# Hybrid attention and convolution block with expert-choice mixture of experts

A Trainium2 kernel in Tile, and a series of changes to it. Each change is traced through the code, then its result is given.

The kernel normalises 528 tokens, projects them, runs four differential-attention heads beside a gated three-tap convolution, and adds the output projection to the input to form `R`. The products use a float32r high part and low part of each operand, and `slot` interleaves the projections with the attention steps. The router then scores every token for 16 experts, VectorE picks the best 66 tokens for each expert, and `gather` fetches their rows from `hn2_d`. Expert weights stream through raw tiles of 8 KiB per partition taken in turn from four pools; TensorE forms the gate, up and down products, and one-hot matmuls bring the rows back into `acc`, which receives the final norm. Semaphores follow from the tracked reads and writes of each tile, a tile waits for a slot of its tag, and the `manual_schedule` blocks keep the written order.

## The kernel

This version passes the check below.

~~~python
import math
from contextlib import ExitStack
import numpy as np
import concourse.bass as bass
import concourse.tile as tile
from concourse import mybir
from concourse._compat import with_exitstack
F32 = mybir.dt.float32
FR = mybir.dt.float32r
I32 = mybir.dt.int32
U32 = mybir.dt.uint32
AF = mybir.ActivationFunctionType
ALU = mybir.AluOpType
AX = mybir.AxisListType
PSUM = bass.MemoryType.PSUM
P = 128
D = 1024
DC = D // P
L = 528
NMETA = 16
HALF = L // 2
NH = 4
HD = 64
NE = 16
CAP = 66
DFF = 2048
EPS = 1e-6
LAM_INIT = 0.8 - 0.6 * math.exp(-0.3 * 0)
TW = 112
T0 = [0, 112, 224, 336, 416]
NT = 5
KEEP = 32
GA, GB = 224, 304
U0 = [16, 144, 272, 400, 0]
RING = (6, 6, 3, 5)
GR = (0, 32, 34)
NRAW = sum(RING)
def halves(ap):
    return ap.rearrange("p (a b) -> p a b", a=2)
def f32(ap):
    return ap.bitcast(F32)
@with_exitstack
def block_kernel(ctx: ExitStack, tc: tile.TileContext, x, meta, mix_g, w_in, conv_w, lq1, lk1, lq2,
                 lk2, sub_g, w_out, ffn_g, w_router, w_gate, w_up, w_down, fin_g, rope, out):
    nc = tc.nc
    hn2_d = nc.dram_tensor("hn2_rows", (L, D), F32, kind="Internal").ap()
    const = ctx.enter_context(tc.tile_pool(name="const", bufs=1))
    psx = ctx.enter_context(ExitStack())
    ps = psx.enter_context(tc.tile_pool(name="ps", bufs=1, space=PSUM))
    def psum(tag, bufs):
        return ps.tile([P, 2 * 512], F32, name=tag, tag=tag, bufs=bufs)
    def pj():
        return psum("pj", 2)
    def sc():
        return psum("sc", 1)
    def tr():
        return psum("tr", 1)
    def two(ap):
        return ap.rearrange("p (a b) -> p a b", a=2)[:, :, :HALF]
    order = ctx.enter_context(ExitStack())
    order.enter_context(tc.manual_schedule())
    hraw = ctx.enter_context(tc.tile_pool(name="hraw", bufs=RING[2]))
    early = ExitStack()
    xp = early.enter_context(tc.tile_pool(name="xp", bufs=8))
    mixc = early.enter_context(tc.tile_pool(name="mixc", bufs=8))
    cvp = early.enter_context(tc.tile_pool(name="cvp", bufs=1))
    late = ExitStack()
    mixa = late.enter_context(tc.tile_pool(name="mixa", bufs=8, side="right"))
    xlp = late.enter_context(tc.tile_pool(name="xlp", bufs=8, side="right"))
    whl = late.enter_context(tc.tile_pool(name="whl", bufs=2, side="right"))
    att = ExitStack()
    rot = att.enter_context(tc.tile_pool(name="rot", bufs=1))
    vp = att.enter_context(tc.tile_pool(name="vp", bufs=1))
    ap_ = att.enter_context(tc.tile_pool(name="ap", bufs=1))
    rpp = att.enter_context(tc.tile_pool(name="rpp", bufs=1))
    smp = att.enter_context(tc.tile_pool(name="smp", bufs=3))
    stk = att.enter_context(tc.tile_pool(name="stk", bufs=12))
    pp = att.enter_context(tc.tile_pool(name="pp", bufs=1))
    rows = [(meta, NMETA, 0), (x[0, 0:128], 128, 16), (x[0, 128:256], 128, 144), (x[0, 256:384], 128, 272),
            (x[0, 384:496], 112, 400), (x[0, 496:512], NMETA, 512)]
    xrow = [[], []]
    def load_x(hf):
        for src, n, c0 in rows:
            t = stk.tile([P, L], F32, name="stk", tag="stk")
            nc.sync.dma_start(t[:n, :512], src[:, hf * 512:(hf + 1) * 512])
            xrow[hf].append((t, n, c0))
    def col_load(name, src, n):
        t = const.tile([P, n], F32, name=name)
        nc.sync.dma_start(t, src.rearrange("(c p) -> p c", p=P))
        return t
    load_x(0)
    gmix = col_load("gmix", mix_g[0], DC)
    rp = rot.tile([P, 2, L], F32, name="rp")
    jp = smp.tile([P, P], I32, name="jp", bufs=1)
    nc.gpsimd.iota(jp, pattern=[[1, P]], base=0, channel_multiplier=-1)
    ident = const.tile([P, P], F32, name="ident")
    nc.vector.tensor_scalar(ident, jp, 0.0, None, op0=ALU.is_equal)
    ones = const.tile([P, 1], F32, name="ones")
    nc.vector.memset(ones, 1.0)
    eps = const.tile([P, 1], F32, name="eps")
    nc.vector.memset(eps, EPS)
    mhalf = const.tile([P, 6], F32, name="mhalf")
    nc.vector.memset(mhalf, -0.5)
    gq = const.tile([P, DC], F32, name="gq")
    nc.vector.tensor_scalar(gq, gmix, HD ** -0.5, None, op0=ALU.mult)
    def rsqrt(dst, ssum, n):
        nc.vector.tensor_scalar(dst, ssum, 1.0 / n, EPS, op0=ALU.mult, op1=ALU.add)
        nc.gpsimd.tensor_tensor(dst, dst, mhalf[:dst.shape[0], :dst.shape[1]], op=ALU.pow)
    gsub = const.tile([P, 1], F32, name="gsub")
    lam4 = smp.tile([P, 4, HD], F32, name="lam4", bufs=1)
    nlam = const.tile([P, 1], F32, name="nlam")
    cw = const.tile([P, 3, NH], F32, name="cw")
    gffn = const.tile([P, DC], F32, name="gffn")
    wr = xlp.tile([P, DC, NE], F32, name="wr", bufs=1)
    def const_loads():
        nc.sync.dma_start(gsub, sub_g[0].rearrange("(c p) -> p c", p=P))
        for i, a in enumerate((lq1, lk1, lq2, lk2)):
            nc.sync.dma_start(lam4[:, i], bass.AP(tensor=a.tensor, offset=a.offset, ap=[[0, P], [1, HD]]))
    def lam_consts():
        nc.vector.tensor_scalar(gsub, gsub, 1.0 - LAM_INIT, None, op0=ALU.mult)
        nc.vector.tensor_tensor(lam4[:, 0::2], lam4[:, 0::2], lam4[:, 1::2], op=ALU.mult)
        lsum = const.tile([P, 2], F32, name="lsum")
        nc.vector.reduce_sum(lsum, lam4[:, 0::2], axis=AX.X)
        nc.scalar.activation(lsum, lsum, AF.Exp)
        nc.vector.tensor_tensor(nlam, lsum[:, 1:2], lsum[:, 0:1], op=ALU.subtract)
        nc.vector.tensor_scalar(nlam, nlam, -LAM_INIT, None, op0=ALU.add)
    def late_loads():
        for j in range(3):
            nc.sync.dma_start(cw[:, j], conv_w[0, j].rearrange("(c p) -> p c", p=P))
        nc.sync.dma_start(gffn, ffn_g[0].rearrange("(c p) -> p c", p=P))
        nc.sync.dma_start(wr, w_router[0].rearrange("(c p) e -> p c e", p=P))
    def wr_gain():
        nc.gpsimd.tensor_tensor(wr, wr, gffn[:, :, None].to_broadcast([P, DC, NE]), op=ALU.mult)
    XH, XL = [], []
    def x_turn(pts, cs):
        for t, n, c0 in xrow[cs[0] // 4]:
            for c in cs:
                nc.tensor.transpose(pts[c][:, c0:c0 + n], t[:n, (c % 4) * P:(c % 4 + 1) * P], ident[:n, :n])
    def x_split(pts, cs):
        for c in cs:
            xh = xp.tile([P, L], FR, name="xh", tag="xh")
            nc.scalar.copy(xh, pts[c][:, :L])
            xl = xlp.tile([P, L], FR, name="xl", tag="xl")
            nc.vector.tensor_tensor(xl, pts[c][:, :L], f32(xh), op=ALU.subtract)
            XH.append(xh)
            XL.append(xl)
    rb = rot.tile([P, L], F32, name="rb")
    rb2 = rot.tile([P, L], F32, name="rb2")
    rt = const.tile([P, NT], F32, name="rt")
    ss = const.tile([P, 2, 6], F32, name="ss")
    nc.vector.memset(ss, 1.0)
    def squares(hf):
        for i, (t, n, _) in enumerate(xrow[hf]):
            if i % 2:
                junk = mixa.tile([P, 512], F32, name="mx", tag="mx")
                nc.vector.scalar_tensor_tensor(junk[:n], t[:n, :512], 1.0, t[:n, :512], op0=ALU.mult,
                                               op1=ALU.mult, accum_out=ss[:n, hf, i:i + 1])
            else:
                junk = mixc.tile([P, 512], F32, name="mx", tag="mx")
                nc.scalar.activation(junk[:n], t[:n, :512], AF.Square, accum_out=ss[:n, hf, i:i + 1])
    rrow = const.tile([P, 6], F32, name="rrow")
    def inv_rms1():
        nc.vector.tensor_tensor(rrow, ss[:, 0], ss[:, 1], op=ALU.add)
        rsqrt(rrow, rrow, D)
    def inv_rms2():
        pr = sc()
        for i, (_, n, c0) in enumerate(xrow[0]):
            nc.tensor.matmul(pr[:, c0:c0 + n], rrow[:n, i:i + 1].to_broadcast([n, P]), ident[:n, :n],
                             start=True, stop=True)
        nc.vector.tensor_copy(rb, pr[:, :L])
        for a in range(2):
            nc.vector.tensor_tensor(rp[:, a], rp[:, a], rb, op=ALU.mult)
        nc.gpsimd.tensor_tensor(rb2, rb, rb, op=ALU.mult)
    def inv_rms3():
        pr2 = tr()
        for t in range(NT):
            nc.tensor.transpose(pr2[:TW, t * P:(t + 1) * P], rb[:, T0[t]:T0[t] + TW], ident)
        nc.vector.tensor_copy(rt[:TW], pr2.rearrange("p (t k) -> p t k", k=P)[:TW, 0:NT, 0])
    HS = (slice(0, HALF), slice(HALF, L))
    def split(src, shape):
        hi = whl.tile(shape, FR, name="wh", tag="wh")
        nc.scalar.copy(hi, src)
        lo = whl.tile(shape, FR, name="wl", tag="wl")
        nc.vector.tensor_tensor(lo, src, f32(hi), op=ALU.subtract)
        return hi, lo
    class Cols:
        raws = 1
        def __init__(self, c0, g):
            self.c0, self.g = c0, g
        def load(self, half):
            t = half().rearrange("p (c f) -> p c f", c=DC)
            nc.sync.dma_start(t, w_in[0, :, self.c0:self.c0 + P].rearrange("(c p) f -> p c f", p=P))
            self.t = t
        def gain(self):
            nc.gpsimd.tensor_tensor(self.t, self.t, self.g[:, :, None].to_broadcast([P, DC, P]), op=ALU.mult)
        def split(self):
            self.hl = split(self.t, [P, DC, P])
        def split_scaled(self):
            hi = whl.tile([P, DC, P], FR, name="wh", tag="wh")
            lo = whl.tile([P, DC, P], FR, name="wl", tag="wl")
            for c in range(DC):
                nc.scalar.activation(hi[:, c], self.t[:, c], AF.Copy, scale=self.g[:, c:c + 1])
            for c in range(DC):
                nc.vector.scalar_tensor_tensor(lo[:, c], self.t[:, c], self.g[:, c:c + 1], f32(hi[:, c]),
                                               op0=ALU.mult, op1=ALU.subtract)
            self.hl = hi, lo
        def mm(self, part):
            hi, lo = self.hl
            if part == 0:
                self.o = pj()
            o = self.o
            for c in range(4 * part, 4 * part + 4):
                for n, (a, b) in enumerate(((lo, XH[c]), (hi, XL[c]), (hi, XH[c]))):
                    for hf in range(2):
                        nc.tensor.matmul(o[:, hf * 512:hf * 512 + HALF], a[:, c], b[:, HS[hf]],
                                         start=c == 0 and n == 0, stop=c == DC - 1 and n == 2)
            return [] if part == 0 else [self.done(two(o))]
    class Outs:
        raws = 1
        def __init__(self, m0, c0, done):
            self.m0, self.c0, self.done = m0, c0, done
        def load(self, half):
            t = half().rearrange("p (c f) -> p c f", c=4)
            nc.sync.dma_start(t, w_out[0, self.m0 * P:(self.m0 + 4) * P, self.c0:self.c0 + 256].rearrange(
                "(c p) f -> p c f", p=P))
            self.t = t
        def gain(self):
            pass
        def split(self):
            self.hl = split(self.t, [P, 4, 256])
        def mm(self, i):
            hi, lo = self.hl
            o = pj()
            for k in range(4):
                m = self.m0 + k
                for n, (a, b) in enumerate(((lo, MH[m]), (hi, ML[m]), (hi, MH[m]))):
                    for hf in range(2):
                        nc.tensor.matmul(o[:, hf * 512:hf * 512 + HALF], a[:, k, i * P:(i + 1) * P],
                                         b[:, HS[hf]], start=k == 0 and n == 0, stop=k == 3 and n == 2)
            return [self.done(two(o), self.c0 // P + i)]
    VW, VH, VL, vraw = [], [], [], []
    def v_load(half):
        for k in range(4):
            t = half().rearrange("p (c f) -> p c f", c=2)
            nc.sync.dma_start(t, w_in[0, k * 256:(k + 1) * 256, SV:SV + 512].rearrange("(c p) f -> p c f", p=P))
            vraw.append(t)
    def v_split(k):
        for c in (2 * k, 2 * k + 1):
            src, g = vraw[k][:, c % 2], gmix[:, c:c + 1]
            hi = mixa.tile([P, 512], FR, name="mx", tag="mx")
            lo = mixc.tile([P, 512], FR, name="mx", tag="mx")
            if c % 2:
                nc.vector.tensor_scalar(hi, src, g, None, op0=ALU.mult)
            else:
                nc.scalar.activation(hi, src, AF.Copy, scale=g)
            nc.vector.scalar_tensor_tensor(lo, src, g, f32(hi), op0=ALU.mult, op1=ALU.subtract)
            VW.append((hi, lo))
    class VTile:
        raws = 0
        def __init__(self, t):
            self.t = t
        def mm(self, part):
            t = self.t
            if part == 0:
                self.o = pj()[:TW, :512]
            o = self.o
            ts = slice(T0[t], T0[t] + TW)
            for c in range(4 * part, 4 * part + 4):
                hi, lo = VW[c]
                for n, (a, b) in enumerate(((XL[c], hi), (XH[c], lo), (XH[c], hi))):
                    nc.tensor.matmul(o, a[:, ts], b, start=c == 0 and n == 0, stop=c == DC - 1 and n == 2)
            return [] if part == 0 else [self.done()]
        def done(self):
            t, o = self.t, self.o
            vh = vp.tile([P, 512], FR, name=f"vh{t}")
            vl = vp.tile([P, 512], FR, name=f"vl{t}")
            nc.scalar.activation(vh[:TW], o, AF.Copy, scale=rt[:TW, t:t + 1])
            nc.vector.scalar_tensor_tensor(vl[:TW], o, rt[:TW, t:t + 1], f32(vh[:TW]), op0=ALU.mult,
                                           op1=ALU.subtract)
            if t == NT - 1:
                nc.vector.memset(f32(vh[:KEEP]), 0.0)
                nc.vector.memset(f32(vl[:KEEP]), 0.0)
            VH.append(vh)
            VL.append(vl)
            yield
    def rotated(o):
        s = rpp.tile([P, L], F32, name="qsw", tag="qsw")
        for b in range(4):
            nc.scalar.copy(halves(s[32 * b:32 * b + 32]), o[32 * (b ^ 1):32 * (b ^ 1) + 32])
        q = rpp.tile([P, L], F32, name="qraw", tag="qraw")
        nc.vector.tensor_tensor(halves(q), o, halves(rp[:, 0]), op=ALU.mult)
        nc.gpsimd.tensor_tensor(s, s, rp[:, 1], op=ALU.mult)
        nc.gpsimd.tensor_tensor(q, q, s, op=ALU.add)
        return q
    LOW, UP = slice(0, 64), slice(64, 128)
    QS, KS = {}, {}
    class QCols(Cols):
        def __init__(self, h):
            super().__init__(SQ + h * P, gq)
            self.h = h
        def done(self, o):
            q = rotated(o)
            yield
            QS[self.h] = [stk.tile([P, L], FR, name="stk", tag="stk") for _ in range(2)]
            for t, own in zip(QS[self.h], (LOW, UP)):
                nc.scalar.copy(t[own], q[own])
            yield
            for t, own, oth in zip(QS[self.h], (LOW, UP), (UP, LOW)):
                nc.vector.tensor_tensor(t[oth], q[own], f32(t[own]), op=ALU.subtract)
            yield
    class KCols(Cols):
        def __init__(self, h):
            super().__init__(SK + h * P, gmix)
            self.h = h
        def done(self, o):
            q = rotated(o)
            yield
            KS[self.h] = [[stk.tile([P, L], FR, name="stk", tag="stk") for _ in range(2)] for _ in range(2)]
            for (hh, _), own, oth in zip(KS[self.h], (LOW, UP), (UP, LOW)):
                nc.scalar.copy(hh[own], q[own])
                nc.scalar.copy(hh[oth], q[own])
            yield
            for (hh, ll), own, oth in zip(KS[self.h], (LOW, UP), (UP, LOW)):
                nc.gpsimd.tensor_tensor(ll[own], q[own], f32(hh[own]), op=ALU.subtract)
                nc.vector.tensor_tensor(ll[oth], q[own], f32(hh[own]), op=ALU.subtract)
            yield
    MH, ML = [None] * DC, [None] * DC
    def mixed(c, src):
        pool = mixa if c < NH else mixc
        MH[c] = pool.tile([P, L], FR, name="mx", tag="mx")
        nc.scalar.copy(MH[c], src)
        ML[c] = pool.tile([P, L], FR, name="mx", tag="mx")
        nc.vector.tensor_tensor(ML[c], src, f32(MH[c]), op=ALU.subtract)
    class Attend:
        def __init__(self, h):
            self.h = h
            self.probs = {}
        def scores(self, t, m):
            Q, K = QS[self.h], KS[self.h]
            qs = slice(T0[t], T0[t] + TW)
            s = sc()
            for n in range(2):
                for hf in range(2):
                    nc.tensor.matmul(s[:TW, hf * 512:hf * 512 + HALF], Q[m][:, qs], K[m][n][:, HS[hf]],
                                     start=n == 0, stop=n == 1)
            self.s2 = two(s)[:TW]
        def exps(self, t, m):
            if m == 0:
                self.st = smp.tile([P, 6], F32, name="st", tag="st")
                self.ex = []
            st = self.st
            nc.vector.tensor_reduce(st[:TW, m:m + 1], self.s2, axis=AX.XY, op=ALU.max, negate=True)
            e = pp.tile([P, L], F32, name=f"p{m}", tag=f"p{m}", bufs=2 - m)
            nc.scalar.activation(halves(e[:TW]), self.s2, AF.Exp, bias=st[:TW, m:m + 1],
                                 accum_out=st[:TW, 2 + m:3 + m])
            self.ex.append(e)
        def combine(self, t):
            st, ex = self.st, self.ex
            nc.vector.reciprocal(st[:TW, 4:6], st[:TW, 2:4])
            nc.vector.tensor_tensor(st[:TW, 5:6], st[:TW, 5:6], nlam[:TW], op=ALU.mult)
            nc.vector.tensor_scalar(ex[0][:TW], ex[0][:TW], st[:TW, 4:5], None, op0=ALU.mult)
            nc.vector.scalar_tensor_tensor(ex[0][:TW], ex[1][:TW], st[:TW, 5:6], ex[0][:TW],
                                           op0=ALU.mult, op1=ALU.add)
            self.probs[t] = ex[0]
        def turn(self, t):
            if t == 0:
                self.aTa = [ap_.tile([P, NT, GA], FR, name=f"aTa{i}", tag=f"aTa{i}") for i in range(2)]
                self.aTb = [ap_.tile([P, NT, GB], FR, name=f"aTb{i}", tag=f"aTb{i}") for i in range(2)]
            p = self.probs.pop(t)
            self.pt = tr().rearrange("p (k q) -> p k q", q=P)
            for k in range(NT):
                nc.tensor.transpose(self.pt[:TW, k, :TW], p[:TW, T0[k]:T0[k] + TW], ident[:TW, :TW])
        def turned(self, t):
            f0 = KEEP if t == NT - 1 else 0
            src = self.pt[:TW, :NT, f0:TW]
            if t < 2:
                dst = [a[:TW, :, t * TW:(t + 1) * TW] for a in self.aTa]
            else:
                b0 = T0[t] + f0 - GA
                dst = [a[:TW, :, b0:b0 + TW - f0] for a in self.aTb]
            nc.scalar.copy(dst[0], src)
            nc.vector.tensor_tensor(dst[1], src, f32(dst[0]), op=ALU.subtract)
        def values(self):
            self.o = o = tr()
            vs = slice(self.h * P, (self.h + 1) * P)
            for (aH, aL), oo in ((self.aTa, o[:, 0:GA]), (self.aTb, o[:, 512:512 + GB])):
                for k in range(NT):
                    for n, (a, b) in enumerate(((VL[k], aH), (VH[k], aL), (VH[k], aH))):
                        nc.tensor.matmul(oo, a[:TW, vs], b[:TW, k], start=k == 0 and n == 0,
                                         stop=k == NT - 1 and n == 2)
        def valued(self):
            self.osb = osb = cvp.tile([P, L], F32, name="osb", tag="osb")
            nc.scalar.copy(osb[:, 0:GA], self.o[:, 0:GA])
            nc.scalar.copy(osb[:, GA:L], self.o[:, 512:512 + GB])
            self.o2 = cvp.tile([P, L], F32, name="o2", tag="o2")
            nc.gpsimd.tensor_tensor(self.o2, osb, osb, op=ALU.mult)
        def sums(self):
            sb = tr()
            for t in range(NT):
                nc.tensor.matmul(sb[:TW, t:t + 1], self.o2[:, T0[t]:T0[t] + TW], ones[:, 0:1],
                                 start=True, stop=True)
            self.sb = sb[:TW, :NT]
        def inverse(self):
            self.ri = ri = smp.tile([P, NT], F32, name="ri", tag="ri", bufs=1)
            rsqrt(ri[:TW], self.sb, P)
        def spread(self):
            self.rb = rb = tr()
            for t in range(NT):
                c0 = T0[t] if t < 2 else 512 + T0[t] - GA
                nc.tensor.matmul(rb[:, c0:c0 + TW], self.ri[:TW, t:t + 1].to_broadcast([TW, P]),
                                 ident[:TW, :TW], start=True, stop=True)
        def normed(self):
            osb = self.osb
            for a, b, c in ((0, GA, 0), (GA, L, 512)):
                nc.vector.scalar_tensor_tensor(osb[:, a:b], osb[:, a:b], gsub, self.rb[:, c:c + b - a],
                                               op0=ALU.mult, op1=ALU.mult)
            yield
            mixed(self.h, osb)
            yield
    CV = {}
    class XCols(Cols):
        def __init__(self, j):
            super().__init__(CX + j * P, gmix)
            self.j = j
        def done(self, o):
            u = cvp.tile([P, L + 2], F32, name="cu", tag="cu")
            nc.scalar.copy(halves(u[:, 1:L + 1]), o)
            nc.gpsimd.memset(u[:, 0:1], 0.0)
            nc.gpsimd.memset(u[:, L + 1:L + 2], 0.0)
            CV[self.j] = u
            yield
    class CCols(Cols):
        def __init__(self, j):
            super().__init__(CC + j * P, gmix)
            self.j = j
        def done(self, o):
            j, u = self.j, CV[self.j]
            nc.vector.tensor_tensor(halves(u[:, 1:L + 1]), halves(u[:, 1:L + 1]), o, op=ALU.mult)
            nc.gpsimd.tensor_tensor(u[:, 1:L + 1], u[:, 1:L + 1], rb2, op=ALU.mult)
            yield
            y = cvp.tile([P, L], F32, name="cy", tag="cy")
            nc.scalar.activation(y, u[:, 1:L + 1], AF.Copy, scale=cw[:, 1, j:j + 1])
            for k in (0, 2):
                nc.vector.scalar_tensor_tensor(y, u[:, k:k + L], cw[:, k, j:j + 1], y, op0=ALU.mult, op1=ALU.add)
            nc.gpsimd.tensor_tensor(y, y, rb, op=ALU.mult)
            CV[j] = y
            yield
    class BCols(Cols):
        def __init__(self, j):
            super().__init__(CB + j * P, gmix)
            self.j = j
        def done(self, o):
            y = CV.pop(self.j)
            nc.vector.tensor_tensor(halves(y), halves(y), o, op=ALU.mult)
            mixed(NH + self.j, y)
            yield
    SQ, SK, SV, CX, CB, CC = (i * 512 for i in range(6))
    R = [None] * DC
    def add_x(o, c):
        s = cvp.tile([P, L + 2 * (c % 2)], F32, name="os", tag=("cy", "cu")[c % 2])[:, :L]
        nc.vector.tensor_tensor(halves(s), o, halves(f32(XL[c])), op=ALU.add)
        R[c] = xlp.tile([P, L], F32, name="xl", tag="xl")
        nc.gpsimd.tensor_tensor(R[c], s, f32(XH[c]), op=ALU.add)
        yield
    units = [QCols(0), KCols(0), VTile(0), VTile(1), QCols(1), KCols(1), VTile(2), VTile(3), VTile(4),
             QCols(2), KCols(2), XCols(0), CCols(0), BCols(0), QCols(3), KCols(3), XCols(1), CCols(1), BCols(1),
             XCols(2), CCols(2), BCols(2), XCols(3), CCols(3), BCols(3)]
    VSLOT = [(0, 1), (1, 0), (1, 1), (2, 0)]
    FIRST = 4
    n_in = len(units)
    units += [Outs(4, c, add_x) for c in range(0, D, 256)]
    last = [Outs(0, c, None) for c in range(0, D, 256)]
    queue_of = [u for u in units if u.raws] + last
    raw_half = [None, 0]
    def half():
        if raw_half[1] % 2 == 0:
            raw_half[0] = hraw.tile([P, 2048], F32, name="raw", tag="raw")
        raw_half[1] += 1
        k = (raw_half[1] - 1) % 2
        return raw_half[0][:, k * 1024:(k + 1) * 1024]
    n_load, n_gain, n_split = [0], [0], [0]
    def loads(n):
        while n_load[0] < min(n, len(queue_of)):
            queue_of[n_load[0]].load(half)
            n_load[0] += 1
    def gains(n):
        while n_gain[0] < min(n, n_load[0]):
            queue_of[n_gain[0]].gain()
            n_gain[0] += 1
    def splits(n):
        while n_split[0] < min(n, len(queue_of)):
            gains(n_split[0] + 1)
            queue_of[n_split[0]].split()
            n_split[0] += 1
    pending = []
    def advance():
        for g in list(pending):
            try:
                next(g)
            except StopIteration:
                pending.remove(g)
    load_x(1)
    loads(2)
    nc.sync.dma_start(rp, rope.rearrange("a p l -> p a l"))
    v_load(half)
    const_loads()
    late_loads()
    pts = {0: tr(), 1: sc(), 2: pj(), 3: pj()}
    x_turn(pts, (0, 1, 2, 3))
    x_split(pts, (0, 1, 2, 3))
    pts = {4: tr(), 5: sc(), 6: pj()}
    x_turn(pts, (4, 5))
    x_turn(pts, (6,))
    x_split(pts, (4, 5))
    queue_of[0].split_scaled()
    n_gain[0] = n_split[0] = 1
    pts[7] = tr()
    x_turn(pts, (7,))
    x_split(pts, (6, 7))
    gains(2)
    squares(0)
    squares(1)
    inv_rms1()
    att_of = [Attend(h) for h in range(NH)]
    used = [0]
    def slot(i):
        u = units[i]
        k = i - FIRST
        if u.raws:
            used[0] += 1
        nxt = used[0] + 1
        cur = (att_of[k // NT], k % NT) if 0 <= k < NH * NT else None
        h1, k1 = divmod(k - NT, NT)
        old = att_of[h1] if 0 <= h1 < NH else None
        for part in range(2):
            if part == 1 and 1 <= k <= NH * NT:
                att_of[(k - 1) // NT].turn((k - 1) % NT)
            if cur:
                cur[0].scores(cur[1], part)
            if part == 0 and old and k1 == 1:
                old.values()
            if part == 0 and old and k1 == 2:
                old.sums()
            if part == 0 and old and k1 == 3:
                old.spread()
            if i == n_in and part == 0:
                advance()
            after = u.mm(part)
            if i == 1 and part == 0:
                inv_rms2()
            if cur:
                cur[0].exps(cur[1], part)
            if part == 0:
                splits(nxt)
            if part == 1 and 1 <= k <= NH * NT:
                att_of[(k - 1) // NT].turned((k - 1) % NT)
            if part == 0 and old and k1 == 1:
                old.valued()
            if part == 0 and old and k1 == 2:
                old.inverse()
            if part == 0 and old and k1 == 3:
                pending.append(old.normed())
            advance()
            if part == 1 and cur:
                cur[0].combine(cur[1])
            if part == 0:
                gains(nxt + 1)
                loads([4, 6][i] if i < 2 else nxt + 4)
            pending.extend(after)
            if (i, part) in VSLOT:
                v_split(VSLOT.index((i, part)))
            if i == 0 and part:
                lam_consts()
            if i == 8 and part:
                wr_gain()
            if i == 1 and part == 0:
                inv_rms3()
    for i in range(len(units)):
        slot(i)
        if i == 0:
            order.close()
    for _ in range(3):
        advance()
    att.close()
    early.close()
    sqp = late.enter_context(tc.tile_pool(name="sqp", bufs=2, side="right", reuse_waits="tile"))
    ring0 = ctx.enter_context(tc.tile_pool(name="ring0", bufs=RING[1], reuse_waits="tile"))
    ring1 = ctx.enter_context(tc.tile_pool(name="ring1", bufs=RING[0], reuse_waits="tile"))
    rings = [(n, p) for n, p in zip(RING, (ring1, ring0, hraw))]
    moe_n = [0]
    def moe_raw():
        i = moe_n[0] % NRAW
        moe_n[0] += 1
        for n, p in rings:
            if i < n:
                return p.tile([P, 2048], F32, name="raw", tag="raw")
            i -= n
    tasks = []
    def gate_up(e):
        return [w[0, e, k * 256:(k + 1) * 256, h * 1024:(h + 1) * 1024].rearrange("(c p) f -> p c f", p=P)
                for h in range(2) for w in (w_gate, w_up) for k in range(4)]
    def down(e):
        for d in range(8):
            rows, cols = slice(d * 256, (d + 1) * 256), slice(0, D)
            if e == NE - 1:
                rows, cols = slice(d % 4 * 512, (d % 4 + 1) * 512), slice(d // 4 * 512, (d // 4 + 1) * 512)
            yield w_down[0, e, rows, cols].rearrange("(c p) f -> p c f", p=P)
    for e in range(NE):
        dn = down(e - 1) if e else None
        for i, t in enumerate(gate_up(e)):
            tasks.append(t)
            if e and i % 2:
                tasks.append(next(dn))
    tasks.extend(down(NE - 1))
    queue = []
    def pump(n, eng=nc.sync):
        while len(queue) < n and tasks:
            t = moe_raw()
            a = tasks.pop(0)
            v = t.rearrange("p (c f) -> p c f", c=a.shape[1])
            if tasks:
                eng.dma_start(v, a)
            else:
                for k in range(2):
                    eng.dma_start(v[:, 2 * k:2 * k + 2], a[:, 2 * k:2 * k + 2])
            queue.append(t)
    pump(RING[0])
    xgp = ctx.enter_context(tc.tile_pool(name="xgp", bufs=1, reuse_waits="tile"))
    accp = ctx.enter_context(tc.tile_pool(name="accp", bufs=1))
    acc = accp.tile([P, 4, D], F32, name="acc")
    rt_p = ctx.enter_context(ExitStack())
    hp = rt_p.enter_context(tc.tile_pool(name="hp", bufs=1, reuse_waits="tile"))
    hm = hp.tile([NMETA, D], F32, name="hm")
    ssum = sqp.tile([P, L], F32, name="ssum", tag="ssum", bufs=1)
    anti = hp.tile([P, CAP], F32, name="anti")
    jq = hp.tile([P, CAP], I32, name="jq")
    nc.gpsimd.iota(jq, pattern=[[1, CAP]], base=1 - CAP, channel_multiplier=1)
    nc.vector.tensor_scalar(anti, jq, 0.0, None, op0=ALU.is_equal)
    jg = hp.tile([P, 3, 32], I32, name="jg")
    for k in range(3):
        nc.gpsimd.iota(jg[:, k], pattern=[[-1, 32]], base=-GR[k], channel_multiplier=1)
    sel = hp.tile([P, 3, 32], F32, name="sel")
    nc.vector.tensor_scalar(sel, jg, 0.0, None, op0=ALU.is_equal)
    nc.vector.memset(sel[:, 2, :64 - GR[2]], 0.0)
    lg = sc()
    for i, u in enumerate(last):
        u.done = lambda o, c: (o, c)
    hT_c, sq_c = {}, []
    lgt = lg[:, :NT * NE].rearrange("p (t e) -> p t e", e=NE)
    def res_pe(c):
        hT = hT_c[c]
        for t in range(NT):
            nc.tensor.matmul(lgt[:, t], hT[:, U0[t]:U0[t] + P], wr[:, c], start=c == 0 and t == 0,
                             stop=c == DC - 1 and t == NT - 1)
        pt = tr()
        for t in range(NT):
            n = P if t < 4 else NMETA
            nc.tensor.transpose(pt[:n, t * P:(t + 1) * P], hT[:, U0[t]:U0[t] + n], ident)
        nc.scalar.copy(acc[:, :, c * P:(c + 1) * P], pt[:, :512].rearrange("p (t k) -> p t k", k=P))
        nc.vector.tensor_copy(hm[:, c * P:(c + 1) * P], pt[:NMETA, 512:640])
    def res_sum(c):
        hT = hT_c[c]
        h2sq = ssum if c == 0 else sqp.tile([P, L], F32, name="sq", tag="sq", bufs=2)
        nc.scalar.activation(h2sq, hT, AF.Square)
        if 0 < c < DC - 1:
            nc.gpsimd.tensor_tensor(ssum, ssum, h2sq, op=ALU.add)
        sq_c[:] = [ssum, h2sq]
    for c in range(DC):
        if c % 2 == 0:
            used[0] += 1
        (o, _), = last[c // 2].mm(c % 2)
        if c:
            res_pe(c - 1)
        if c % 2 == 0:
            splits(used[0] + 1)
        hT = hT_c[c] = R[c]
        nc.vector.tensor_tensor(halves(hT), o, halves(hT), op=ALU.add)
        res_sum(c)
        if c == 0:
            pump(RING[0] + RING[1])
    order2 = ctx.enter_context(ExitStack())
    order2.enter_context(tc.manual_schedule())
    warm = hp.tile([P, 1], F32, name="warm")
    nc.scalar.activation(warm, hT_c[DC - 1][:, 0:1], AF.Exp, scale=0.0)
    res_pe(DC - 1)
    pss = pj()
    for t in range(NT):
        for n, a in enumerate(sq_c):
            nc.tensor.matmul(pss[:, t:t + 1], a[:, U0[t]:U0[t] + P], ones[:, 0:1], start=n == 0, stop=n == 1)
    r2 = hp.tile([P, NT], F32, name="r2")
    rsqrt(r2, pss[:, :NT], D)
    lt = lgt
    af = hp.tile([P, NT, NE], F32, name="af")
    mx = hp.tile([P, NT], F32, name="mx")
    nc.vector.reduce_max(mx, lt, axis=AX.X)
    nc.vector.tensor_tensor(af, lt, mx[:, :, None].to_broadcast([P, NT, NE]), op=ALU.subtract)
    nc.vector.tensor_tensor(af, af, r2[:, :, None].to_broadcast([P, NT, NE]), op=ALU.mult)
    nc.scalar.activation(af, af, AF.Exp)
    pump(NRAW - RING[3])
    late.close()
    ring2 = ctx.enter_context(tc.tile_pool(name="ring2", bufs=RING[3], side="right", reuse_waits="tile"))
    rings.append((RING[3], ring2))
    nc.vector.reduce_sum(mx, af, axis=AX.X)
    nc.vector.reciprocal(mx, mx)
    nc.vector.tensor_tensor(af, af, mx[:, :, None].to_broadcast([P, NT, NE]), op=ALU.mult)
    for t in range(NT):
        if t % 2 == 0:
            hn2 = ring2.tile([P, 2048], F32, name="raw", tag="raw")
        n = P if t < 4 else NMETA
        hn = hn2[:n, (t % 2) * D:(t % 2 + 1) * D]
        nc.scalar.activation(hn, acc[:, t] if t < 4 else hm, AF.Copy, scale=r2[:n, t:t + 1])
        nc.sync.dma_start(hn2_d[U0[t]:U0[t] + n], hn)
    pump(NRAW - RING[3] + 2)
    paf = sc()
    aff = hp.tile([P, HALF], F32, name="aff")
    nc.vector.memset(aff[:48], -1.0)
    for t in range(NT):
        n = P if t < 4 else NMETA
        nc.tensor.transpose(paf[0:NE, t * P:t * P + n], af[:n, t], ident[:n, :n])
    nc.vector.tensor_copy(aff[0:NE, :NMETA], paf[0:NE, 512:528])
    nc.vector.tensor_copy(aff[0:NE, NMETA:], paf[0:NE, :HALF - NMETA])
    nc.vector.tensor_copy(aff[32:32 + NE], paf[0:NE, HALF - NMETA:512])
    NR = (CAP + 7) // 8
    vals = hp.tile([P, NR * 8], F32, name="vals")
    idxu = hp.tile([P, NR * 8], U32, name="idxu")
    for k in range(NR):
        ks = slice(k * 8, k * 8 + 8)
        nc.vector.max(vals[:48, ks], aff[:48])
        nc.vector.max_index(idxu[:48, ks], vals[:48, ks], aff[:48])
        if k < NR - 1:
            nc.vector.match_replace(aff[:48], vals[:48, ks], aff[:48], -1.0)
    idxf = hp.tile([P, NR * 8], F32, name="idxf")
    nc.vector.tensor_copy(idxf[:48], idxu[:48])
    nc.vector.tensor_scalar(idxf[32:48], idxf[32:48], float(HALF), None, op0=ALU.add)
    pti = tr()
    nc.tensor.transpose(pti[:NR * 8, 0:48], vals[:48], ident[:48, :48])
    nc.tensor.transpose(pti[:NR * 8, 512:560], idxf[:48], ident[:48, :48])
    vi = hp.tile([P, 2, 48], F32, name="vi")
    nc.vector.tensor_copy(vi[:CAP], pti.rearrange("p (a b) -> p a b", a=2)[:CAP, :, :48])
    prv = sc()[:CAP, :2 * NE].rearrange("p (a e) -> p a e", a=2)
    nc.tensor.matmul(prv, anti[:CAP, :CAP], vi[:CAP, :, 32:48], start=True, stop=True)
    vals2 = hp.tile([P, 2, NE], F32, name="vals2")
    idxf2, gT = vals2[:, 0], vals2[:, 1]
    idxT = const.tile([P, NE], I32, name="idxT")
    keep = hp.tile([P, NE], F32, name="keep")
    nc.vector.tensor_tensor(keep[:CAP], vi[:CAP, 0, :NE], prv[:, 0], op=ALU.is_ge)
    nc.vector.tensor_tensor(idxf2[:CAP], vi[:CAP, 1, :NE], prv[:, 1], op=ALU.subtract)
    nc.vector.tensor_tensor(idxf2[:CAP], idxf2[:CAP], keep[:CAP], op=ALU.mult)
    nc.vector.tensor_tensor(idxf2[:CAP], idxf2[:CAP], prv[:, 1], op=ALU.add)
    nc.vector.tensor_copy(idxT[:CAP], idxf2[:CAP])
    nc.vector.tensor_tensor(gT[:CAP], vi[:CAP, 0, :NE], prv[:, 0], op=ALU.max)
    def gather(e):
        xg = xgp.tile([CAP, D], F32, name="xg", tag="xg")
        nc.gpsimd.indirect_dma_start(out=xg, out_offset=None, in_=hn2_d,
                                     in_offset=bass.IndirectOffsetOnAxis(ap=idxT[:CAP, e:e + 1], axis=0))
        return xg
    xg = gather(0)
    pp96 = pj()
    nc.tensor.matmul(pp96[:96, :2 * NE], sel[:CAP].rearrange("p a b -> p (a b)"),
                     vals2[:CAP].rearrange("p a b -> p (a b)"), start=True, stop=True)
    at96 = const.tile([P, 2 * NE], F32, name="at96")
    last = const.tile([P, 2], F32, name="last")
    nc.vector.tensor_copy(at96[:96], pp96[:96, :2 * NE])
    nc.vector.tensor_copy(last[:CAP], vals2[:CAP, :, NE - 1])
    pump(NRAW, nc.gpsimd)
    order2.close()
    rt_p.close()
    wk = ctx.enter_context(tc.tile_pool(name="wk", bufs=1, reuse_waits="tile"))
    psx.close()
    psm = ctx.enter_context(ExitStack())
    ps2 = psm.enter_context(tc.tile_pool(name="ps2", bufs=1, space=PSUM, reuse_waits="tile"))
    NF = DFF // P
    HS = [wk.tile([P, NF, CAP], F32, name=f"H{i}") for i in range(2)]
    tok = wk.tile([96, 512], mybir.dt.int16, name="tok")
    nc.gpsimd.iota(tok, pattern=[[1, 512]], base=NMETA, channel_multiplier=0)
    def banks(tag, n):
        return ps2.tile([P, n, 512], F32, name=tag, tag=tag, bufs=1)
    def nextw():
        pump(NRAW)
        return queue.pop(0)
    def prod(out, w, c0, x, first, last):
        for q in range(2):
            nc.tensor.matmul(out[64 * q:64 * q + 64], w[:, c0 + 64 * q:c0 + 64 * q + 64], x, start=first, stop=last,
                             skip_group_check=True)
    def at(t, i):
        return t[:, i // 4, i % 4 * CAP:(i % 4 + 1) * CAP]
    def four(t, k):
        return t[:, k, :4 * CAP].rearrange("p (c n) -> p c n", n=CAP)
    def turn_x(X, xg, k):
        t = banks("T", 1)
        for i in range(4):
            nc.tensor.transpose(at(t, i), xg[:, (4 * k + i) * P:(4 * k + i + 1) * P], ident[:CAP, :CAP])
        nc.vector.tensor_tensor(X[:, 4 * k:4 * k + 4], four(t, 0),
                                gffn[:, 4 * k:4 * k + 4, None].to_broadcast([P, 4, CAP]), op=ALU.mult)
    def new_x():
        return wk.tile([P, DC, CAP], F32, name="X", tag="X", bufs=2)
    def down_piece(y, H, d):
        w = nextw()
        for r in range(3):
            ob, ci = ((0, 0), (0, 1), (1, 0))[r]
            o = ci * 1024 + ob * 512
            for g in range(3):
                nc.tensor.matmul(y[32 * g:32 * g + 32, ob], H[:, 2 * d + ci, GR[g]:GR[g] + 32], w[:, o:o + 512],
                                 start=d == 0 and r != 1, stop=d == 7 and r != 0, skip_group_check=True)
            nc.tensor.matmul(y[96:128, r], H[:, 2 * d + 1, GR[r]:GR[r] + 32], w[:, 1536:2048], start=d == 0, stop=d == 7,
                             skip_group_check=True)
    def down_rows(y, e):
        gate = at96[:96, NE + e:NE + e + 1]
        yh = wk.tile([96, D], FR, name="yh", tag="yh")
        yl = wk.tile([96, D], FR, name="yl", tag="yl")
        tmp = wk.tile([96, 512], F32, name="tmp", tag="tmp")
        a, b = slice(0, 512), slice(512, D)
        nc.scalar.activation(yh[:, a], y[:96, 0], AF.Copy, scale=gate)
        nc.vector.scalar_tensor_tensor(yl[:, a], y[:96, 0], gate, f32(yh[:, a]), op0=ALU.mult, op1=ALU.subtract)
        for g in range(3):
            gs = slice(32 * g, 32 * g + 32)
            nc.scalar.activation(tmp[gs], y[96:128, g], AF.Copy, scale=at96[gs, NE + e:NE + e + 1])
        nc.vector.scalar_tensor_tensor(tmp, y[:96, 1], gate, tmp, op0=ALU.mult, op1=ALU.add)
        nc.scalar.copy(yh[:, b], tmp)
        nc.vector.tensor_tensor(yl[:, b], tmp, f32(yh[:, b]), op=ALU.subtract)
        oh = wk.tile([96, 512], FR, name="oh", tag="oh")
        nc.gpsimd.tensor_scalar(oh, tok, at96[:96, e:e + 1], None, op0=ALU.is_equal)
        return oh, yh, yl
    def to_tokens(po, rows, d):
        oh, yh, yl = rows
        hf, t = divmod(d, 4)
        hfs = slice(hf * 512, (hf + 1) * 512)
        for n, b in enumerate((yh, yl)):
            nc.tensor.matmul(po, oh[:, t * P:(t + 1) * P], b[:, hfs], start=n == 0, stop=n == 1)
        nc.vector.tensor_tensor(acc[:, t, hfs], acc[:, t, hfs], po, op=ALU.add)
    order3 = ctx.enter_context(ExitStack())
    order3.enter_context(tc.manual_schedule())
    X = new_x()
    for k in range(2):
        turn_x(X, xg, k)
    xg = gather(1)
    rows = None
    for e in range(NE):
        H = HS[e % 2]
        y = banks("y", 3) if e else None
        i = 0
        for h in range(2):
            for n in range(2):
                t = banks("GU"[n], 2)
                for k in range(4):
                    w = nextw()
                    for ci in range(2):
                        c = 2 * k + ci
                        for j in range(8):
                            prod(at(t, j), w, ci * 1024 + j * P, X[:, c], c == 0 and j % 4 == 0, c == DC - 1)
                    if i % 2 and rows is not None:
                        to_tokens(banks("T", 1)[:, 0], rows, i // 2)
                    if i % 2 and e:
                        down_piece(y, HS[(e - 1) % 2], i // 2)
                    i += 1
                    if i in (10, 12) and e + 1 < NE:
                        if i == 10:
                            Xn = new_x()
                        turn_x(Xn, xg, i // 2 - 5)
                        if i == 12 and e + 2 < NE:
                            xg = gather(e + 2)
                for k in range(2):
                    dst = H[:, 8 * h + 4 * k:8 * h + 4 * k + 4]
                    src = four(t, k)
                    if n == 0:
                        nc.scalar.activation(dst, src, AF.Silu)
                    else:
                        nc.vector.tensor_tensor(dst, dst, src, op=ALU.mult)
        if e:
            rows = down_rows(y, e - 1)
        X = Xn
    order3.close()
    gfin = xgp.tile([P, D], F32, name="xg", tag="xg")
    nc.gpsimd.dma_start(gfin, bass.AP(tensor=fin_g.tensor, offset=fin_g.offset, ap=[[0, P], [1, D]]))
    g = last[:CAP, 1:2]
    hT = H
    yhl, po = [], {}
    psm.close()
    psy = ctx.enter_context(tc.tile_pool(name="psy", bufs=1, space=PSUM, reuse_waits="tile"))
    ps1 = ctx.enter_context(tc.tile_pool(name="ps1", bufs=6, space=PSUM, reuse_waits="tile"))
    hs = [acc[:, t] for t in range(4)]
    def bank():
        return ps1.tile([P, 512], F32, name="bk", tag="bk")
    ys = [psy.tile([P, 512], F32, name=f"ys{k}") for k in range(2)]
    def by_token(t, hf):
        po[t, hf] = bank()
        for n, b in enumerate(yhl[hf]):
            nc.tensor.matmul(po[t, hf], oh[:, t * P:(t + 1) * P], b, start=n == 0, stop=n == 1)
    fs = [wk.tile([P, 4], F32, name="fs", tag="fs", bufs=4) for t in range(4)]
    o, hg = [], []
    for k in range(2):
        t = moe_raw()
        o += [t[:, :D], t[:, D:]]
    t = moe_raw()
    hg = [t[:, k * 512:(k + 1) * 512] for k in range(4)]
    def add(t, hf):
        hfs = slice(hf * 512, (hf + 1) * 512)
        nc.vector.tensor_tensor(hs[t][:, hfs], hs[t][:, hfs], po[t, hf], op=ALU.add)
        nc.scalar.activation(o[t][:, hfs], hs[t][:, hfs], AF.Square, accum_out=fs[t][:, hf:hf + 1])
    for i in range(8):
        w = nextw()
        hf, d = divmod(i, 4)
        for ci in range(4):
            f = 4 * d + ci
            for j in range(4):
                prod(ys[hf][:, j * CAP:(j + 1) * CAP], w, ci * 512 + j * P, hT[:, f], f == 0 and j == 0, f == NF - 1)
        to_tokens(bank(), rows, i)
        if i == 1:
            oh = moe_raw()[:CAP, :512].bitcast(FR)
            yraw = moe_raw()[:CAP].bitcast(FR)
            nc.gpsimd.tensor_scalar(oh, tok[:CAP], last[:CAP, 0:1], None, op0=ALU.is_equal)
        if d == 3:
            yh, yl = (yraw[:, k * 512:(k + 1) * 512] for k in (2 * hf, 2 * hf + 1))
            yT = moe_raw()[:, :4 * CAP]
            nc.vector.tensor_copy(yT, ys[hf][:, :4 * CAP])
            yt = bank()[:CAP]
            for j in range(4):
                nc.tensor.transpose(yt[:, j * P:(j + 1) * P], yT[:, j * CAP:(j + 1) * CAP], ident)
            nc.scalar.activation(yh, yt, AF.Copy, scale=g)
            nc.vector.scalar_tensor_tensor(yl, yt, g, f32(yh), op0=ALU.mult, op1=ALU.subtract)
            yhl.append((yh, yl))
        if i == 6:
            for t in range(4):
                by_token(t, 0)
                add(t, 0)
                nc.vector.tensor_scalar(fs[t][:, 0:1], fs[t][:, 0:1], 1.0 / D, EPS, op0=ALU.mult, op1=ALU.add)
                nc.gpsimd.tensor_tensor(hg[t], hs[t][:, :512], gfin[:, :512], op=ALU.mult)
    for t in range(4):
        by_token(t, 1)
    tail = ctx.enter_context(ExitStack())
    tail.enter_context(tc.manual_schedule())
    def inv(t):
        f = fs[t]
        nc.vector.tensor_scalar(f[:, 2:3], f[:, 1:2], 1.0 / D, f[:, 0:1], op0=ALU.mult, op1=ALU.add)
        nc.gpsimd.tensor_tensor(f[:, 3:4], f[:, 2:3], mhalf[:, 0:1], op=ALU.pow)
    def scaled(t):
        r = fs[t][:, 3:4]
        nc.scalar.activation(o[t][:, :512], hg[t], AF.Copy, scale=r)
        nc.vector.scalar_tensor_tensor(o[t][:, 512:], hs[t][:, 512:], r, gfin[:, 512:], op0=ALU.mult, op1=ALU.mult)
        nc.sync.dma_start(out[0, t * P:(t + 1) * P], o[t])
    add(0, 1)
    add(1, 1)
    inv(0)
    add(2, 1)
    inv(1)
    scaled(0)
    add(3, 1)
    inv(2)
    scaled(1)
    inv(3)
    scaled(2)
    scaled(3)
def rope_tables():
    inv = (10000.0 ** (-np.arange(0, HD, 2) / HD)).astype(np.float32)
    ang = (np.arange(L, dtype=np.float32)[None, :] * inv[:, None]).astype(np.float32).astype(np.float64)
    cos, sin = np.cos(ang), np.sin(ang)
    return np.stack([np.concatenate([cos] * 4), np.concatenate([-sin, sin] * 2)]).astype(np.float32)
_INS = ["x", "meta_tokens", "mix_norm_g", "w_in", "conv_w", "lambda_q1", "lambda_k1", "lambda_q2", "lambda_k2",
        "attn_subln_g", "w_out", "ffn_norm_g", "w_router", "w_gate", "w_up", "w_down", "final_norm_g"]
def kernel(**inputs):
    import concourse.bacc as _bacc
    from concourse.bass_utils import run_bass_kernel_spmd as _run
    nc = _bacc.Bacc("TRN2", target_bir_lowering=False, num_devices=1)
    arrays, args = {}, []
    for name, a in [(n, inputs[n]) for n in _INS] + [("rope", rope_tables())]:
        a = np.ascontiguousarray(a)
        arrays[f"in_{name}"] = a
        args.append(nc.dram_tensor(f"in_{name}", a.shape, mybir.dt.from_np(a.dtype), kind="ExternalInput").ap())
    args.append(nc.dram_tensor("out_0", (1, 512, D), F32, kind="ExternalOutput").ap())
    with tile.TileContext(nc) as tc:
        block_kernel(tc, *args)
    r = _run(nc, [arrays], core_ids=[0])
    return r.results[0]["out_0"]
~~~

## The check

Each version is built for the chip and then run in the instruction-level simulator with its race detector on. The run must end, and the outputs must be finite and agree with the reference within bounds. A version can fail by a data race (a PSUM bank conflict among them), a semaphore race, a deadlock, NaN or inf, wrong values, a read of memory that it has not written, or a refusal by the build. The simulator fills memory that was never written with NaN and refuses most reads of bytes that still belong to an earlier tile. Tile gives a tile its slot at its first write; tiles of one tag take their slots in the order in which the code first writes them, while other ready work may be reordered; a deadlock over slots is found when the kernel is built.

## Change 1, to the kernel above

~~~diff
--- before.py
+++ after.py
@@ -648,10 +648,15 @@
     hT_c, sq_c = {}, []
     lgt = lg[:, :NT * NE].rearrange("p (t e) -> p t e", e=NE)
     def res_pe(c):
+        res_lg(c)
+        res_rows(c)
+    def res_lg(c):
         hT = hT_c[c]
         for t in range(NT):
             nc.tensor.matmul(lgt[:, t], hT[:, U0[t]:U0[t] + P], wr[:, c], start=c == 0 and t == 0,
                              stop=c == DC - 1 and t == NT - 1)
+    def res_rows(c):
+        hT = hT_c[c]
         pt = tr()
         for t in range(NT):
             n = P if t < 4 else NMETA
@@ -682,11 +687,14 @@
     order2.enter_context(tc.manual_schedule())
     warm = hp.tile([P, 1], F32, name="warm")
     nc.scalar.activation(warm, hT_c[DC - 1][:, 0:1], AF.Exp, scale=0.0)
-    res_pe(DC - 1)
+    res_lg(DC - 1)
     pss = pj()
+    nc.vector.tensor_tensor(ssum, ssum, sq_c[1], op=ALU.add)
     for t in range(NT):
-        for n, a in enumerate(sq_c):
-            nc.tensor.matmul(pss[:, t:t + 1], a[:, U0[t]:U0[t] + P], ones[:, 0:1], start=n == 0, stop=n == 1)
+        nc.tensor.matmul(pss[:, t:t + 1], ssum[:, U0[t]:U0[t] + P], ones[:, 0:1], start=True, stop=True)
+    aff = hp.tile([P, HALF], F32, name="aff")
+    nc.vector.memset(aff[:48], -1.0)
+    res_rows(DC - 1)
     r2 = hp.tile([P, NT], F32, name="r2")
     rsqrt(r2, pss[:, :NT], D)
     lt = lgt
@@ -712,8 +720,6 @@
         nc.sync.dma_start(hn2_d[U0[t]:U0[t] + n], hn)
     pump(NRAW - RING[3] + 2)
     paf = sc()
-    aff = hp.tile([P, HALF], F32, name="aff")
-    nc.vector.memset(aff[:48], -1.0)
     for t in range(NT):
         n = P if t < 4 else NMETA
         nc.tensor.transpose(paf[0:NE, t * P:t * P + n], af[:n, t], ident[:n, :n])
~~~

The change splits `res_pe` into `res_lg` and `res_rows`, adds the last `h2sq` into `ssum` on VectorE so that `pss` takes one matmul per `t`, and moves the `aff` memset and the last `res_rows` around it. Two things are to be checked: whether `ssum` holds each chunk's squares exactly once when `pss` is formed, and whether `acc` and `hm` are complete before `hn` is scaled from them.

For c = 0, `h2sq` is `ssum` itself, so the Square writes chunk 0 there. `if 0 < c < DC - 1:` adds chunks 1 to 6 on GpSimd, and `sq_c[1]` is chunk 7 after the loop. The new VectorE add reads both tiles, so it waits for GpSimd and ScalarE, and the `pss` matmuls wait for it. That makes eight chunks, each once. Every column of `pss` takes one matmul with start set; a start clears written-bits in the bank, not data, as the Trainium skill's page "PSUM — Partial Sum Buffer" states, so earlier columns keep their sums.

`res_pe(c - 1)` runs for c = 1 to 7 and calls both halves for chunks 0 to 6. `res_lg(DC - 1)` and `res_rows(DC - 1)` serve chunk 7. Each `res_rows` fills 128 columns of `acc` and of `hm`, and 8 × 128 = 1024 = `D`. Its `tr` slot is freed by chunk 6's two copies, which wait on no later line. All eight calls stand ahead of the activation that writes `hn`, so that read waits for complete rows.

Verdict: it passes the check.

Result: the version passed the check.

## Change 2, to the kernel above

~~~diff
--- before.py
+++ after.py
@@ -922,22 +922,31 @@
         if i == 6:
             for t in range(4):
                 by_token(t, 0)
-                add(t, 0)
-                nc.vector.tensor_scalar(fs[t][:, 0:1], fs[t][:, 0:1], 1.0 / D, EPS, op0=ALU.mult, op1=ALU.add)
-                nc.gpsimd.tensor_tensor(hg[t], hs[t][:, :512], gfin[:, :512], op=ALU.mult)
     for t in range(4):
         by_token(t, 1)
+    fs = [wk.tile([P, 4], F32, name="fs", tag="fs", bufs=4) for t in range(4)]
+    o = [moe_raw()[:, :D] for t in range(4)]
+    CUT = 832
     tail = ctx.enter_context(ExitStack())
     tail.enter_context(tc.manual_schedule())
+    def add(t, hf):
+        hfs = slice(hf * 512, (hf + 1) * 512)
+        nc.vector.tensor_tensor(hs[t][:, hfs], hs[t][:, hfs], po[t, hf], op=ALU.add)
+        nc.scalar.activation(o[t][:, hfs], hs[t][:, hfs], AF.Square, accum_out=fs[t][:, hf:hf + 1])
     def inv(t):
         f = fs[t]
         nc.vector.tensor_scalar(f[:, 2:3], f[:, 1:2], 1.0 / D, f[:, 0:1], op0=ALU.mult, op1=ALU.add)
         nc.gpsimd.tensor_tensor(f[:, 3:4], f[:, 2:3], mhalf[:, 0:1], op=ALU.pow)
     def scaled(t):
         r = fs[t][:, 3:4]
-        nc.scalar.activation(o[t][:, :512], hg[t], AF.Copy, scale=r)
-        nc.vector.scalar_tensor_tensor(o[t][:, 512:], hs[t][:, 512:], r, gfin[:, 512:], op0=ALU.mult, op1=ALU.mult)
+        nc.vector.scalar_tensor_tensor(o[t][:, :CUT], hs[t][:, :CUT], r, gfin[:, :CUT], op0=ALU.mult, op1=ALU.mult)
+        nc.scalar.activation(o[t][:, CUT:], hs[t][:, CUT:], AF.Copy, scale=r)
+        nc.gpsimd.tensor_tensor(o[t][:, CUT:], o[t][:, CUT:], gfin[:, CUT:], op=ALU.mult)
         nc.sync.dma_start(out[0, t * P:(t + 1) * P], o[t])
+    for t in range(4):
+        add(t, 0)
+    for t in range(4):
+        nc.vector.tensor_scalar(fs[t][:, 0:1], fs[t][:, 0:1], 1.0 / D, EPS, op0=ALU.mult, op1=ALU.add)
     add(0, 1)
     add(1, 1)
     inv(0)
~~~

The change moves the first-half `add` calls into the manually scheduled tail, allocates `fs` and `o` anew there, and splits the final scaling at `CUT` among VectorE, ScalarE and GpSimd. Two things are to be checked: whether the eight `po` tiles can share six `bk` slots with `add(t, 0)` issued after every `by_token`, and whether the new `o` tiles get free slots from `moe_raw`.

`ps1` has six `bk` slots. At i = 6, `by_token(t, 0)` takes four, and only the tail's `add(t, 0)` reads them. At i = 7, `to_tokens` and `yt` use the other two; their readers on VectorE and ScalarE free them for `po[0, 1]` and `po[1, 1]`. `po[2, 1]` and `po[3, 1]` need the slots of `po[0, 0]` and `po[1, 0]`. The VectorE adds that open the tail free those, and they need only `acc` and the finished first-half products. TensorE waits for VectorE and no wait points back.

The 384 weight tasks leave `moe_n` at 384. The early `o` and `hg` take numbers 384 to 386, but nothing writes them, so they hold no slot. `oh`, `yraw` and two `yT` take 387 to 390. The new `o` take 391 to 394, residues 11 to 14 of 20: one `ring0` slot and three of `hraw`. Tasks 366 to 374 stood last in these two pools, and the expert loop consumes tasks up to 375. The early `fs` are unwritten too, so the new four get the tag's four slots.

Verdict: it passes the check.

Result: the version passed the check.

## Change 3, on top of change 2

~~~diff
--- before.py
+++ after.py
@@ -32,8 +32,7 @@
 KEEP = 32
 GA, GB = 224, 304
 U0 = [16, 144, 272, 400, 0]
-RING = (6, 6, 3, 5)
-GR = (0, 32, 34)
+RING = (6, 6, 3, 4)
 NRAW = sum(RING)
 def halves(ap):
     return ap.rearrange("p (a b) -> p a b", a=2)
@@ -636,12 +635,11 @@
     jq = hp.tile([P, CAP], I32, name="jq")
     nc.gpsimd.iota(jq, pattern=[[1, CAP]], base=1 - CAP, channel_multiplier=1)
     nc.vector.tensor_scalar(anti, jq, 0.0, None, op0=ALU.is_equal)
-    jg = hp.tile([P, 3, 32], I32, name="jg")
-    for k in range(3):
-        nc.gpsimd.iota(jg[:, k], pattern=[[-1, 32]], base=-GR[k], channel_multiplier=1)
+    jg = hp.tile([P, 3, 22], I32, name="jg")
+    nc.gpsimd.iota(jg, pattern=[[-22, 3], [-1, 22]], base=0, channel_multiplier=1)
     sel = hp.tile([P, 3, 32], F32, name="sel")
-    nc.vector.tensor_scalar(sel, jg, 0.0, None, op0=ALU.is_equal)
-    nc.vector.memset(sel[:, 2, :64 - GR[2]], 0.0)
+    nc.gpsimd.memset(sel, 0.0)
+    nc.vector.tensor_scalar(sel[:, :, :22], jg, 0.0, None, op0=ALU.is_equal)
     lg = sc()
     for i, u in enumerate(last):
         u.done = lambda o, c: (o, c)
@@ -770,8 +768,10 @@
     psm = ctx.enter_context(ExitStack())
     ps2 = psm.enter_context(tc.tile_pool(name="ps2", bufs=1, space=PSUM, reuse_waits="tile"))
     NF = DFF // P
-    HS = [wk.tile([P, NF, CAP], F32, name=f"H{i}") for i in range(2)]
-    tok = wk.tile([96, 512], mybir.dt.int16, name="tok")
+    HS = [wk.tile([P, NF, 3, 32], F32, name=f"H{i}") for i in range(2)]
+    for h_ in HS:
+        nc.gpsimd.memset(h_, 0.0)
+    tok = wk.tile([96, 512], I32, name="tok")
     nc.gpsimd.iota(tok, pattern=[[1, 512]], base=NMETA, channel_multiplier=0)
     def banks(tag, n):
         return ps2.tile([P, n, 512], F32, name=tag, tag=tag, bufs=1)
@@ -800,9 +800,9 @@
             ob, ci = ((0, 0), (0, 1), (1, 0))[r]
             o = ci * 1024 + ob * 512
             for g in range(3):
-                nc.tensor.matmul(y[32 * g:32 * g + 32, ob], H[:, 2 * d + ci, GR[g]:GR[g] + 32], w[:, o:o + 512],
+                nc.tensor.matmul(y[32 * g:32 * g + 32, ob], H[:, 2 * d + ci, g], w[:, o:o + 512],
                                  start=d == 0 and r != 1, stop=d == 7 and r != 0, skip_group_check=True)
-            nc.tensor.matmul(y[96:128, r], H[:, 2 * d + 1, GR[r]:GR[r] + 32], w[:, 1536:2048], start=d == 0, stop=d == 7,
+            nc.tensor.matmul(y[96:128, r], H[:, 2 * d + 1, r], w[:, 1536:2048], start=d == 0, stop=d == 7,
                              skip_group_check=True)
     def down_rows(y, e):
         gate = at96[:96, NE + e:NE + e + 1]
@@ -860,8 +860,8 @@
                         if i == 12 and e + 2 < NE:
                             xg = gather(e + 2)
                 for k in range(2):
-                    dst = H[:, 8 * h + 4 * k:8 * h + 4 * k + 4]
-                    src = four(t, k)
+                    dst = H[:, 8 * h + 4 * k:8 * h + 4 * k + 4, :, :22]
+                    src = four(t, k).rearrange("p c (g n) -> p c g n", n=22)
                     if n == 0:
                         nc.scalar.activation(dst, src, AF.Silu)
                     else:
@@ -876,8 +876,8 @@
     hT = H
     yhl, po = [], {}
     psm.close()
-    psy = ctx.enter_context(tc.tile_pool(name="psy", bufs=1, space=PSUM, reuse_waits="tile"))
     ps1 = ctx.enter_context(tc.tile_pool(name="ps1", bufs=6, space=PSUM, reuse_waits="tile"))
+    psy = ctx.enter_context(tc.tile_pool(name="psy", bufs=1, space=PSUM))
     hs = [acc[:, t] for t in range(4)]
     def bank():
         return ps1.tile([P, 512], F32, name="bk", tag="bk")
@@ -886,24 +886,13 @@
         po[t, hf] = bank()
         for n, b in enumerate(yhl[hf]):
             nc.tensor.matmul(po[t, hf], oh[:, t * P:(t + 1) * P], b, start=n == 0, stop=n == 1)
-    fs = [wk.tile([P, 4], F32, name="fs", tag="fs", bufs=4) for t in range(4)]
-    o, hg = [], []
-    for k in range(2):
-        t = moe_raw()
-        o += [t[:, :D], t[:, D:]]
-    t = moe_raw()
-    hg = [t[:, k * 512:(k + 1) * 512] for k in range(4)]
-    def add(t, hf):
-        hfs = slice(hf * 512, (hf + 1) * 512)
-        nc.vector.tensor_tensor(hs[t][:, hfs], hs[t][:, hfs], po[t, hf], op=ALU.add)
-        nc.scalar.activation(o[t][:, hfs], hs[t][:, hfs], AF.Square, accum_out=fs[t][:, hf:hf + 1])
     for i in range(8):
         w = nextw()
         hf, d = divmod(i, 4)
         for ci in range(4):
             f = 4 * d + ci
             for j in range(4):
-                prod(ys[hf][:, j * CAP:(j + 1) * CAP], w, ci * 512 + j * P, hT[:, f], f == 0 and j == 0, f == NF - 1)
+                prod(ys[hf][:, j * CAP:(j + 1) * CAP], w, ci * 512 + j * P, hT[:, f, :, :22], f == 0 and j == 0, f == NF - 1)
         to_tokens(bank(), rows, i)
         if i == 1:
             oh = moe_raw()[:CAP, :512].bitcast(FR)
@@ -911,7 +900,7 @@
             nc.gpsimd.tensor_scalar(oh, tok[:CAP], last[:CAP, 0:1], None, op0=ALU.is_equal)
         if d == 3:
             yh, yl = (yraw[:, k * 512:(k + 1) * 512] for k in (2 * hf, 2 * hf + 1))
-            yT = moe_raw()[:, :4 * CAP]
+            yT = wk.tile([P, 4 * CAP], F32, name="yT", tag="yT")
             nc.vector.tensor_copy(yT, ys[hf][:, :4 * CAP])
             yt = bank()[:CAP]
             for j in range(4):
~~~

The change pads `HS` to three groups of 32 columns with 22 used, rebuilds `sel` to match, shrinks the last ring to four, and alters `tok`, `yT`, the PSUM pools and the earlier `fs`/`o` setup. Two things are to be checked: whether columns 22 to 31 of each `HS` group are zero whenever `down_piece` reads them, and whether four `ring2` slots serve both `hn2` and the pumped tiles.

`nc.gpsimd.memset(h_, 0.0)` covers all 3 × 32 columns of both `HS` tiles. Afterwards Silu and the multiply write only `:22` of each group, and `four(t, k)` supplies 66 = 3 × 22 columns. Columns 22 to 31 therefore stay zero for every expert. `jg` is p − 22g − n, so `sel` puts token 22g + n in row 32g + n of `at96`, matching `H`; padded rows get gate 0 and index 0, which `tok`, starting at 16, never equals.

`hn2` takes three of four `ring2` slots. `pump(NRAW - RING[3] + 2)` brings the queue to 17, two more tiles: one takes the fourth slot, the other waits for the first `hn2`, whose DMAs are issued earlier and need only ScalarE. `pump(NRAW, nc.gpsimd)` adds two, for the other `hn2` slots, whose DMAs also stand earlier. No release needs a later line.

For space, 19 raw tiles of 8,192 bytes, `acc` and `xg` make 176,128. That leaves about 36,700 of about 208 KiB for `wk`, which needs 32,032, and the small `const`.

Verdict: it passes the check.

Result: the version passed the check.

## Change 4, on top of change 3

~~~diff
--- before.py
+++ after.py
@@ -32,7 +32,7 @@
 KEEP = 32
 GA, GB = 224, 304
 U0 = [16, 144, 272, 400, 0]
-RING = (6, 6, 3, 4)
+RING = (6, 6, 3, 5)
 NRAW = sum(RING)
 def halves(ap):
     return ap.rearrange("p (a b) -> p a b", a=2)
~~~

The change raises the last entry of `RING` from four to five, which gives `ring2` one more slot and raises `NRAW` to 20. Two things are to be checked: whether the fifth `ring2` slot fits in SBUF beside the padded `HS`, the int32 `tok` and the other `wk` tiles, and whether the `hn2` and pumped tiles obtain their `ring2` slots in the order in which they are written.

A raw tile takes 2048 × 4 = 8,192 bytes per partition, and `NRAW` is now 6 + 6 + 3 + 5 = 20, so the rings hold 163,840 bytes. When `wk` opens, the attention pools, `late` and `hp` are closed, while `acc` with 16,384 bytes and `xg` with 4,096 stay. That is 184,320. The Trainium skill's page "SBUF — State Buffer" gives about 208 KiB usable, about 212,800 bytes, so about 28,500 remain before `const` is counted.

`wk` asks for two `HS` tiles at 16 × 96 × 4, 12,288 together; `tok` 2,048; two `X` 4,224; `yh` and `yl` 8,192; `tmp` and `oh` 4,096; `yT` 1,056; `fs` 128, its four slots padded to 32 bytes each. The sum is 32,032, which is about 3,500 more than the space.

In `ring2`, three `hn2` tiles and the two tiles that bring the queue to 17 fill five slots, and the last three pumped tiles wait for `hn2` DMAs already issued. That order closes, but `wk` has no room and the build stops at its allocation.

Verdict: the build refuses it.

Result: the version was refused by the build.

~~~text
ValueError: Not enough space for pool "wk" with 31.28125 kb per partition, max_allocated=0 in MemoryType.SB. There was 26.65625 kb per partition left
  Pool allocated at kernel.py:766
  line 969, in kernel: block_kernel(tc, *args)
~~~

## Change 5, on top of change 1

~~~diff
--- before.py
+++ after.py
@@ -720,12 +720,19 @@
         nc.sync.dma_start(hn2_d[U0[t]:U0[t] + n], hn)
     pump(NRAW - RING[3] + 2)
     paf = sc()
+    aff = hp.tile([P, HALF], F32, name="aff")
+    nc.vector.memset(aff[:48], -1.0)
     for t in range(NT):
         n = P if t < 4 else NMETA
         nc.tensor.transpose(paf[0:NE, t * P:t * P + n], af[:n, t], ident[:n, :n])
     nc.vector.tensor_copy(aff[0:NE, :NMETA], paf[0:NE, 512:528])
     nc.vector.tensor_copy(aff[0:NE, NMETA:], paf[0:NE, :HALF - NMETA])
     nc.vector.tensor_copy(aff[32:32 + NE], paf[0:NE, HALF - NMETA:512])
+    def spin(n):
+        junk = pj()
+        for k in range(n):
+            nc.tensor.matmul(junk[:, k % 2 * 512:k % 2 * 512 + 512], ident, acc[:, 0, :512], start=True, stop=True)
+    spin(10)
     NR = (CAP + 7) // 8
     vals = hp.tile([P, NR * 8], F32, name="vals")
     idxu = hp.tile([P, NR * 8], U32, name="idxu")
@@ -764,6 +771,7 @@
     pp96 = pj()
     nc.tensor.matmul(pp96[:96, :2 * NE], sel[:CAP].rearrange("p a b -> p (a b)"),
                      vals2[:CAP].rearrange("p a b -> p (a b)"), start=True, stop=True)
+    spin(5)
     at96 = const.tile([P, 2 * NE], F32, name="at96")
     last = const.tile([P, 2], F32, name="last")
     nc.vector.tensor_copy(at96[:96], pp96[:96, :2 * NE])
~~~

The change allocates and fills `aff` a second time just before its transposes, and adds `spin`, which issues 10 and later 5 matmuls into a `pj` tile that nothing reads. Two things are to be checked: whether the second `aff` can take the single slot of its tag from the first, and whether each `junk` tile gets a `pj` slot without disturbing `pp96` before `at96` is copied.

The first `aff` is written by one memset ahead of `res_rows(DC - 1)`, and the name is bound again before any line reads it. `hp` has one slot per tag. The first tile's only access is that VectorE memset, which `manual_schedule` keeps ahead of the second, so its slot is released and the second `aff` takes it. All 48 rows are set to -1.0 again before the three copies and `nc.vector.max`.

`pj` has two slots. After the last two products come `pss`, the first `junk`, `pp96` and the second `junk`, in that order. The VectorE adds into `hT` free the products' slots for `pss` and the first `junk`. `pss` is released when `rsqrt` reads it on VectorE, and `pp96` takes its slot. The first `junk` is touched only by its ten matmuls, so it is released when they complete, and the second `junk` takes that slot while `pp96` keeps its own until `at96` is copied. Each matmul reads `ident` and `acc[:, 0, :512]`, which chunks 0 to 3 filled, and writes 512 fp32 columns, one bank.

Verdict: it passes the check.

Result: the version passed the check.

## Change 6, on top of change 5

~~~diff
--- before.py
+++ after.py
@@ -720,8 +720,6 @@
         nc.sync.dma_start(hn2_d[U0[t]:U0[t] + n], hn)
     pump(NRAW - RING[3] + 2)
     paf = sc()
-    aff = hp.tile([P, HALF], F32, name="aff")
-    nc.vector.memset(aff[:48], -1.0)
     for t in range(NT):
         n = P if t < 4 else NMETA
         nc.tensor.transpose(paf[0:NE, t * P:t * P + n], af[:n, t], ident[:n, :n])
~~~

The change removes the later allocation and memset of `aff`, leaving the one before `res_rows(DC - 1)`, and keeps both `spin` calls. Two things are to be checked: whether rows 16 to 31 of the remaining `aff` hold -1.0 when `nc.vector.max` reads `aff[:48]`, and whether the `junk` tiles of `spin` share the two `pj` slots with `pss` and `pp96` without overwriting live data.

`nc.vector.memset(aff[:48], -1.0)` stands ahead of `res_rows(DC - 1)`, and `aff` is now the only tile of its tag in `hp`, so it keeps its slot until its last reader. The later copies write `aff[0:NE]`, 16 + 248 = 264 columns, and `aff[32:32 + NE]`, another 264. Nothing but the memset touches rows 16 to 31 before `nc.vector.max` reads `aff[:48]`. In each round `match_replace` can only put -1.0 back, so those rows hold -1.0 throughout.

The `pj` tiles after the loop are `pss`, `junk` of `spin(10)`, `pp96` and `junk` of `spin(5)`, for two slots. `pss` is read by the VectorE scaling in `rsqrt`, which frees its slot for `pp96`. The first `junk` has ten matmul writes and no reader, so its slot is free once they finish; TensorE matmuls finish in program order. The second `junk` takes that slot. `pp96` holds the other until the copy to `at96` has read it, so the five matmuls never reach live data.

Verdict: it passes the check.

Result: the version passed the check.
